# Column-halved final products in the last FFN output pair: `mul`, `whole` and the `by_halves` option of `pair`

A Trainium2 kernel in Tile, reviewed for correctness before it was run.

## The reference

~~~python
import math
import jax, jax.numpy as jnp
from jax import lax
import numpy as np
D_MODEL = 2048
BATCH = 1
SEQ = 256
DEPTH = 1
HEAD_DIM = 128
N_MEM = 256
GRID_W = 64
DIL_PAIRS = ((128, 1), (512, 4), (2048, 16))
A_HEADS_PER_GROUP = 2
A_HEADS = A_HEADS_PER_GROUP * len(DIL_PAIRS)
A_BLOCK = 64
B_Q_HEADS = 6
B_KV_HEADS = 2
B_QBLOCK = 128
ROPE_THETA = 10000.0
C_HEADS = 4
N_BRANCH = 3
REL_BUCKETS = 32
REL_MAX_DIST = 1024
D_FF = -(-8 * D_MODEL // (3 * 256)) * 256
EPS = 1e-6
NEG = -1e30
A_W = A_HEADS * HEAD_DIM
A_OUT_W = A_HEADS_PER_GROUP * HEAD_DIM
B_QW = B_Q_HEADS * HEAD_DIM
B_KVW = B_KV_HEADS * HEAD_DIM
C_W = C_HEADS * HEAD_DIM
IN_SPLITS = (A_W, A_W, A_W, B_QW, B_KVW, B_KVW, C_W, N_BRANCH * D_MODEL)
IN_W = sum(IN_SPLITS)
kernel_name = "hybrid_gated_dilated_gqa_mem_encoder"
def rms_norm(x, g):
    xf = x.astype(jnp.float32)
    y = xf * lax.rsqrt(jnp.mean(xf * xf, axis=-1, keepdims=True) + EPS)
    return (y * g.astype(jnp.float32)).astype(x.dtype)
def split_heads(t, h):
    return t.reshape(t.shape[0], t.shape[1], h, HEAD_DIM)
def t5_bucket(rel):
    nb = REL_BUCKETS // 2
    ret = jnp.where(rel > 0, nb, 0)
    n = jnp.abs(rel)
    max_exact = nb // 2
    large = max_exact + (jnp.log(jnp.maximum(n, 1).astype(jnp.float32) / max_exact)
                         / math.log(REL_MAX_DIST / max_exact) * (nb - max_exact)).astype(jnp.int32)
    large = jnp.minimum(large, nb - 1)
    return ret + jnp.where(n < max_exact, n, large)
def dilated_group(q, k, v, bias_tab, window, dil):
    b, s, h, dh = q.shape
    L = s // dil
    radius = window // (2 * dil)
    n = b * dil
    def to_res(t):
        return t.reshape(b, L, dil, h, dh).transpose(0, 2, 1, 3, 4).reshape(n, L, h, dh)
    qr, kr, vr = to_res(q), to_res(k), to_res(v)
    nb = -(-L // A_BLOCK)
    lp = nb * A_BLOCK
    side = -(-radius // A_BLOCK)
    pad = side * A_BLOCK
    wk = (2 * side + 1) * A_BLOCK
    qb = jnp.pad(qr, ((0, 0), (0, lp - L), (0, 0), (0, 0))).reshape(n, nb, A_BLOCK, h, dh)
    def band(t):
        tp = jnp.pad(t, ((0, 0), (pad, lp - L + pad), (0, 0), (0, 0))).reshape(n, nb + 2 * side, A_BLOCK, h, dh)
        return jnp.concatenate([tp[:, i:i + nb] for i in range(2 * side + 1)], axis=2)
    kb, vb = band(kr), band(vr)
    rel = (jnp.arange(wk) - pad)[None, :] - jnp.arange(A_BLOCK)[:, None]
    bias = bias_tab[t5_bucket(rel * dil)].transpose(2, 0, 1).astype(jnp.float32)
    k_pos = jnp.arange(nb)[:, None] * A_BLOCK - pad + jnp.arange(wk)[None, :]
    valid = (jnp.abs(rel) <= radius)[None] & ((k_pos >= 0) & (k_pos < L))[:, None, :]
    sc = jnp.einsum('nbqhd,nbkhd->nbhqk', qb, kb, preferred_element_type=jnp.float32) / math.sqrt(dh)
    sc = jnp.where(valid[None, :, None], sc + bias[None, None], NEG)
    m = jnp.max(sc, axis=-1, keepdims=True)
    p = jnp.exp(sc - m)
    l = jnp.sum(p, axis=-1, keepdims=True)
    o = jnp.einsum('nbhqk,nbkhd->nbqhd', p, vb.astype(jnp.float32))
    o = o / l[..., 0].transpose(0, 1, 3, 2)[..., None]
    lse = (m + jnp.log(l))[..., 0].transpose(0, 1, 3, 2)
    o = o.reshape(n, lp, h, dh)[:, :L]
    lse = lse.reshape(n, lp, h)[:, :L]
    o = o.reshape(b, dil, L, h, dh).transpose(0, 2, 1, 3, 4).reshape(b, s, h, dh)
    lse = lse.reshape(b, dil, L, h).transpose(0, 2, 1, 3).reshape(b, s, h)
    return o, lse
def axial_rope_tables(s):
    rows = s // GRID_W
    r = jnp.repeat(jnp.arange(rows), GRID_W).astype(jnp.float32)
    c = jnp.tile(jnp.arange(GRID_W), rows).astype(jnp.float32)
    nf = HEAD_DIM // 4
    inv = ROPE_THETA ** (-jnp.arange(nf, dtype=jnp.float32) / nf)
    ang = jnp.concatenate([r[:, None] * inv, c[:, None] * inv], axis=-1)
    return jnp.cos(ang), jnp.sin(ang)
def apply_rope(x, cos, sin):
    b, s, h, dh = x.shape
    xf = x.astype(jnp.float32).reshape(b, s, h, dh // 2, 2)
    x0, x1 = xf[..., 0], xf[..., 1]
    c, sn = cos[None, :, None, :], sin[None, :, None, :]
    out = jnp.stack([x0 * c - x1 * sn, x0 * sn + x1 * c], axis=-1)
    return out.reshape(b, s, h, dh).astype(x.dtype)
def gqa_blocks(q, k, v):
    b, s, hq, dh = q.shape
    g = hq // B_KV_HEADS
    nblk = s // B_QBLOCK
    qb = q.reshape(b, nblk, B_QBLOCK, B_KV_HEADS, g, dh).transpose(1, 0, 2, 3, 4, 5)
    def one_block(qq):
        sc = jnp.einsum('bqkgd,bskd->bkgqs', qq, k, preferred_element_type=jnp.float32) / math.sqrt(dh)
        p = jax.nn.softmax(sc, axis=-1)
        return jnp.einsum('bkgqs,bskd->bqkgd', p, v.astype(jnp.float32)).astype(q.dtype)
    o = lax.map(one_block, qb)
    return o.transpose(1, 0, 2, 3, 4, 5).reshape(b, s, hq * dh)
def setup_inputs(seed: int = 0) -> dict:
    key = jax.random.key(seed)
    ks = jax.random.split(key, 24)
    f32 = jnp.float32
    def w(k, shape, fan_in):
        return jax.random.normal(k, shape, f32) * (fan_in ** -0.5)
    def gain(k, shape):
        return 1.0 + 0.05 * jax.random.normal(k, shape, f32)
    Dp = DEPTH
    return {
        "x": jax.random.normal(ks[0], (BATCH, SEQ, D_MODEL), f32),
        "mem": jax.random.normal(ks[1], (BATCH, N_MEM, D_MODEL), f32),
        "rel_bias": 0.5 * jax.random.normal(ks[2], (REL_BUCKETS, A_HEADS), f32),
        "g_mix": gain(ks[3], (Dp, D_MODEL)),
        "w_in": w(ks[4], (Dp, D_MODEL, IN_W), D_MODEL),
        "g_qa": gain(ks[5], (Dp, HEAD_DIM)),
        "g_ka": gain(ks[6], (Dp, HEAD_DIM)),
        "g_qb": gain(ks[7], (Dp, HEAD_DIM)),
        "g_kb": gain(ks[8], (Dp, HEAD_DIM)),
        "g_mem": gain(ks[9], (Dp, D_MODEL)),
        "w_mem_kv": w(ks[10], (Dp, D_MODEL, 2 * C_W), D_MODEL),
        "g_qc": gain(ks[11], (Dp, HEAD_DIM)),
        "g_kc": gain(ks[12], (Dp, HEAD_DIM)),
        "w_br_a": w(ks[13], (Dp, A_OUT_W, D_MODEL), A_OUT_W),
        "w_br_b": w(ks[14], (Dp, B_QW, D_MODEL), B_QW),
        "w_br_c": w(ks[15], (Dp, C_W, D_MODEL), C_W),
        "w_o": w(ks[16], (Dp, D_MODEL, D_MODEL), D_MODEL),
        "g_ffn": gain(ks[17], (Dp, D_MODEL)),
        "w_ffn_in": w(ks[18], (Dp, D_MODEL, 2 * D_FF), D_MODEL),
        "w_ffn_out": w(ks[19], (Dp, D_FF, D_MODEL), D_FF),
    }
def reference(x, mem, rel_bias, g_mix, w_in, g_qa, g_ka, g_qb, g_kb, g_mem, w_mem_kv,
              g_qc, g_kc, w_br_a, w_br_b, w_br_c, w_o, g_ffn, w_ffn_in, w_ffn_out):
    b, s, _ = x.shape
    cos, sin = axial_rope_tables(s)
    offs = np.cumsum((0,) + IN_SPLITS)
    for layer in range(DEPTH):
        h = rms_norm(x, g_mix[layer])
        proj = h @ w_in[layer]
        qa, ka, va, qb, kb, vb, qc, gt = [proj[..., offs[i]:offs[i + 1]] for i in range(len(IN_SPLITS))]
        qa = rms_norm(split_heads(qa, A_HEADS), g_qa[layer])
        ka = rms_norm(split_heads(ka, A_HEADS), g_ka[layer])
        va = split_heads(va, A_HEADS)
        outs, lses = [], []
        for gi, (win, dil) in enumerate(DIL_PAIRS):
            sl = slice(gi * A_HEADS_PER_GROUP, (gi + 1) * A_HEADS_PER_GROUP)
            o, lse = dilated_group(qa[:, :, sl], ka[:, :, sl], va[:, :, sl], rel_bias[:, sl], win, dil)
            outs.append(o)
            lses.append(lse)
        wgt = jax.nn.softmax(jnp.stack(lses), axis=0)
        oa = jnp.sum(wgt[..., None] * jnp.stack(outs), axis=0).reshape(b, s, A_OUT_W).astype(x.dtype)
        qb = apply_rope(rms_norm(split_heads(qb, B_Q_HEADS), g_qb[layer]), cos, sin)
        kb = apply_rope(rms_norm(split_heads(kb, B_KV_HEADS), g_kb[layer]), cos, sin)
        ob = gqa_blocks(qb, kb, split_heads(vb, B_KV_HEADS))
        mkv = rms_norm(mem, g_mem[layer]) @ w_mem_kv[layer]
        kc = rms_norm(split_heads(mkv[..., :C_W], C_HEADS), g_kc[layer])
        vc = split_heads(mkv[..., C_W:], C_HEADS)
        qc = rms_norm(split_heads(qc, C_HEADS), g_qc[layer])
        sc = jnp.einsum('bqhd,bmhd->bhqm', qc, kc, preferred_element_type=jnp.float32) / math.sqrt(HEAD_DIM)
        pc = jax.nn.softmax(sc, axis=-1)
        oc = jnp.einsum('bhqm,bmhd->bqhd', pc, vc.astype(jnp.float32)).reshape(b, s, C_W).astype(x.dtype)
        gates = jax.nn.sigmoid(gt.astype(jnp.float32)).reshape(b, s, N_BRANCH, D_MODEL)
        merged = (gates[:, :, 0] * (oa @ w_br_a[layer]).astype(jnp.float32)
                  + gates[:, :, 1] * (ob @ w_br_b[layer]).astype(jnp.float32)
                  + gates[:, :, 2] * (oc @ w_br_c[layer]).astype(jnp.float32)).astype(x.dtype)
        x = x + merged @ w_o[layer]
        hf = rms_norm(x, g_ffn[layer]) @ w_ffn_in[layer]
        x = x + (jax.nn.silu(hf[..., :D_FF]) * hf[..., D_FF:]) @ w_ffn_out[layer]
    return x
_drawn_inputs = setup_inputs
def setup_inputs(seed=0):
    import zlib
    import numpy as np
    out = dict(_drawn_inputs(seed))
    spreads = {}
    factors = {'g_mix': 6.194,
     'g_qa': 8.0,
     'g_ka': 8.0,
     'g_qb': 8.0,
     'g_kb': 8.0,
     'g_mem': 8.0,
     'g_qc': 8.0,
     'g_kc': 8.0,
     'g_ffn': 8.0}
    for name, (base, spread) in spreads.items():
        noise = np.random.default_rng([zlib.crc32(name.encode()), seed]).standard_normal(out[name].shape)
        drawn = base * np.exp(spread * noise) if base else spread * noise
        out[name] = __import__('jax').numpy.asarray(drawn.astype(out[name].dtype))
    for name, factor in factors.items():
        out[name] = (out[name] * factor).astype(out[name].dtype)
    return out
~~~

## The kernel before

This version passed the check below.

Parts that the change does not touch are left out, as marked.

~~~python
import math
from contextlib import ExitStack
import numpy as np
import concourse.bass as bass
import concourse.tile as tile
from concourse import mybir
from concourse.masks import make_identity
from concourse._compat import with_exitstack
F32 = mybir.dt.float32
F32R = mybir.dt.float32r
I32 = mybir.dt.int32
AF = mybir.ActivationFunctionType
ALU = mybir.AluOpType
AX = mybir.AxisListType
P = 128
S = 256
T = S // P
D = 2048
KT = D // P
HD = 128
DFF = 5632
NC = 512
KF = DFF // P
PK = 2
AHEAD = 4
HEAD_GAINS = ("qa", "ka", "qb", "kb", "qc", "kc")
HEAD_LAG, SM_LAG, EVAC_LAG, PV_LAG = 5, 6, 3, 2
EPS = 1e-6
SCALE = 1.0 / math.sqrt(HD)
NEG = -1e30
A_HEADS, B_HEADS, B_KV, C_HEADS = 6, 6, 2, 4
DILS = ((64, 1), (64, 4), (64, 16))
BUCKETS, MAX_DIST = 32, 1024
GRID_W, THETA = 64, 10000.0
RELS = 2 * S - 1
_OFF = {"qa": 0, "ka": 6, "va": 12, "qb": 18, "kb": 24, "vb": 26, "qc": 28}
SLOTS = [(s[:2], int(s[2])) for s in """
    qc0 qc1 qc2 qc3  kb0 qb0 qb1 qb2  kb1 qb3 qb4 vb0  qb5 vb1 va0 va2
    ka0 ka2 ka4 qa0  qa2 qa4 ka1 ka3  ka5 qa1 qa3 qa5  va4 va1 va3 va5""".split()]
MEM_SLOTS = [("kc", _i) for _i in range(4)] + [("vc", _i) for _i in range(4)]
STEPS_GATE = [
# ... lines 42 to 44 left out
STEPS_O = ("l0 X0 . r0 W0 . P0 Y0 . Q0 .", "Z0 D2 H0 D3 d2 D6 d3 D7 D4 D5", "d6 d7 d4 d5")
STEPS_O2 = ("l0 X0 . r0 W0 . P0 Y0 . Q0 .", "Z0 D2 H0 D3 d2 D4 D5 d3 D6 D7", "d4 d5 d6 d7")
STEPS_FFN0 = ("l0 l1 X0 X1 . r0 W0 . r1 W1 . P0 P1 . Y0 Q0 Q1 Y1", "Z0 Z1 D6 H0 D7 H1 D4 D5", "d6 d7 d4 d5")
STEPS_FFN = ("l0 l1 X0 X1 . r0 W0 r1 W1 P0 P1 . Y0 Y1 . Q0 Q1 .", "Z0 Z1 D4 H0 D5 H1 D6 D7", "d4 d5 d6 d7")
STEPS_LAST = ("l0 l1 X0 X1 . r0 W0 . r1 W1 . P0 P1 . Y0 Q0 Q1 Y1", "Z0 Z1 H0 H1 D4 D5", "d4 d5")
STEPS_LAST2 = ("l0 l1 X0 X1 . r0 W0 r1 W1 P0 P1 . Y0 Q0 Q1 Y1", "Z0 Z1 D4 H0 D5 H1 d4 d5", "")
class InOrder:
# ... lines 52 to 68 left out
    def follow(self, ins):
        if self.on:
            last = self.before.get(ins.ins.engine)
            if last is not None:
                self.tc.add_manual_dep(ins.ins, last, mybir.DependencyInfo(mybir.DependencyClass.NoSync,
# ... lines 74 to 77 left out
def encoder_block(ctx: ExitStack, tc: tile.TileContext, a: dict, out: bass.AP):
    nc = InOrder(tc)
    const = ctx.enter_context(tc.tile_pool(name="const", bufs=1))
    small = ctx.enter_context(tc.tile_pool(name="small", bufs=4))
    wp = ctx.enter_context(tc.tile_pool(name="wp", bufs=4))
    rp = ctx.enter_context(tc.tile_pool(name="rp", bufs=6, side="right"))
    big = ctx.enter_context(tc.tile_pool(name="big", bufs=11, side="right"))
    mid = ctx.enter_context(tc.tile_pool(name="mid", bufs=5, side="right"))
    dram = ctx.enter_context(tc.tile_pool(name="dram", bufs=1, space=bass.MemoryType.DRAM))
    heads = ExitStack()
    early = heads.enter_context(tc.tile_pool(name="early", bufs=1))
    small.tile([P, 16], F32, name="fill", bufs=1)
    psum = ctx.enter_context(tc.tile_pool(name="psum", bufs=4, space=bass.MemoryType.PSUM))
    def s8(shape, name, dt=F32R, pool=None):
        return (pool or big).tile(shape, dt, name=name, tag="s8")
    def s4(shape, name, dt=F32):
        return mid.tile(shape, dt, name=name, tag="s4")
    def bank(name, tag="at"):
        return psum.tile([P, NC], F32, name=name, tag=tag, bufs=2 if tag in ("c1", "tp") else 4)
    def split(hi, lo, src, scale=None):
        if scale is None:
            nc.scalar.activation(hi, src, AF.Copy)
# ... lines 100 to 103 left out
    def root_of(v, shape, to):
        y = small.tile(shape, F32, name="rs_y")
        h = small.tile(shape, I32, name="rs_h")
        nc.follow(nc.vector.tensor_scalar(h, v.bitcast(I32), 1, None, op0=ALU.logical_shift_right))
        nc.follow(nc.vector.tensor_scalar(y.bitcast(I32), h, -1.0, float(0x5F3759DF), op0=ALU.mult, op1=ALU.add))
        for _ in range(3):
            yield 1
            t = small.tile(shape, F32, name="rs_t")
            y2 = small.tile(shape, F32, name="rs_y")
# ... lines 113 to 122 left out
    def row_scale(ss, r):
        v = small.tile([P, T], F32, name="rs_v")
# ... lines 125 to 162 left out
    def load(src, k0, nk, parts=1, between=None):
        place = free.pop(0)
        raw = place[0].tile([P, PK, NC], F32, name=place[1], bufs=1)
# ... lines 166 to 175 left out
    def product(src, lhs, nk, head=(), beside={}):
# ... lines 177 to 179 left out
        while k0 < nk:
            n = head[0] if head else min(PK, nk - k0)
            head = head[1:]
            if k0 in beside:
                start(beside[k0])
            lhs(k0)
            raw = load(src, k0, n)
            hi = wp.tile([P, PK, NC], F32R, name="whi", bufs=4)
            lo = wp.tile([P, PK, NC], F32R, name="wlo", bufs=4)
            split(hi[:, :n], lo[:, :n], raw[:, :n])
            release(raw)
            for i in range(n):
                k = k0 + i
                xh, xl = lhs(k)
                for t in range(T):
                    c = slice(t * P, (t + 1) * P)
                    nc.tensor.matmul(ps[t], lhsT=xh[:, c], rhs=hi[:, i], start=(k == 0), stop=False)
                    nc.tensor.matmul(ps[t], lhsT=xh[:, c], rhs=lo[:, i], start=False, stop=False)
                    nc.tensor.matmul(ps[t], lhsT=xl[:, c], rhs=hi[:, i], start=False, stop=(k == nk - 1))
                tick()
            k0 += n
        return ps
    def load_T(src, g, tag):
        tiles = [s8([P, 4, 2, S], tag) for _ in range(KT // 4)]
        raws, fetched, have = {}, set(), set()
        def get(k, fetch=False, n=2):
# ... lines 206 to 208 left out
            if k0 not in raws:
                raws[k0] = early.tile([P, 2, S], F32, name="rawT", bufs=4)
            if not fetched.intersection(ks):
                nc.sync.dma_start(out=raws[k0][:, ks[0] - k0:ks[0] - k0 + n],
                                  in_=src[k0 // 2].rearrange("p (k s) -> p k s", s=S)[:, ks[0] - k0:ks[0] - k0 + n])
            fetched.update(ks)
            if not fetch:
                for i in ks:
                    if i not in have:
                        have.add(i)
                        split(tl[:, i % 4, 0], tl[:, i % 4, 1], raws[k0][:, i - k0], g[:, i:i + 1])
            return tl[:, k % 4, 0], tl[:, k % 4, 1]
        get.tiles = tiles
        return get
    known = set()
    def row_sums(src, r, pace, name):
        ss = small.tile([P, T, 2], F32, name="rss", bufs=1)
        for t in range(T):
            for h in range(2):
                rows = s4([P, D // 2], "rows")
                nc.sync.dma_start(out=rows, in_=src[t * P:(t + 1) * P, h * (D // 2):(h + 1) * (D // 2)])
                yield pace
                nc.scalar.activation(rows, rows, AF.Square, accum_out=ss[:, t, h:h + 1])
        sr = small.tile([P, T], F32, name="ss", bufs=1)
# ... lines 233 to 235 left out
        known.add(name)
    def transposed(src, dst, g=None, lag=1, also=None):
        full = None
        for h in range(2):
# ... lines 240 to 242 left out
            for k in range(2):
                for t in range(T):
                    nc.tensor.transpose(tp[:, k * S + t * P:k * S + (t + 1) * P],
                                        src[t][:, (2 * h + k) * P:(2 * h + k + 1) * P], ident)
            if g is None:
                d = dst(2 * h, 2)
                split(d[0], d[1], tp.rearrange("p (k s) -> p k s", s=S))
            else:
                for k in range(2):
                    d = dst(2 * h + k, 1)
                    split(d[0], d[1], tp[:, k * S:(k + 1) * S], g(2 * h + k))
            if also is not None:
                if full is None:
                    full = s4([P, 2, 4, P], "ffull")
                to, of = full[:, :, 2 * h:2 * h + 2], tp.rearrange("p (k t s) -> p k t s", t=T, s=P)
                if g is None:
                    nc.scalar.activation(to, of, AF.Copy)
                else:
                    for k in range(2):
                        nc.scalar.activation(to[:, k], of[:, k], AF.Copy, scale=g(2 * h + k))
        if also is not None:
            token_sums(full, also)
    def token_sums(full, to):
        raw = s4([P, 2, 4, P], "fraw")
        nc.vector.tensor_sub(raw[:, :, :2], full[:, :, :2], full[:, :, 1::2])
        nc.vector.tensor_sub(raw[:, :, 2], raw[:, :, 1], full[:, :, 0])
        nc.vector.tensor_add(raw[:, :, 3], raw[:, :, 2], full[:, :, 2])
        split(to[:, :, 0], to[:, :, 1], raw)
    gT = const.tile([P, 3, KT], F32, name="gT")
    nc.scalar.dma_start(out=gT, in_=a["g_rows"])
    ident = const.tile([P, P], F32, name="ident")
    make_identity(tc.nc, ident)
    idle = bank("idle", "tp")
    for _ in range(8):
        nc.tensor.matmul(idle[:, :P], lhsT=ident, rhs=ident, start=True, stop=True)
    two = const.tile([P, 2], F32, name="two")
    nc.vector.memset(two[:, :1], 1.0)
    nc.scalar.activation(two[:, 1:], two[:, :1], AF.Copy)
    gh = early.tile([P, 6, HD], F32, name="gh")
    rope = early.tile([P, 2, T, HD // 2], F32, name="rope")
    turns = early.tile([P, 2, 2, T, HD], F32, name="turns")
    relb = const.tile([P, A_HEADS], F32, name="relb")
    def constants():
        v = a["g_heads"]
        nc.sync.dma_start(out=gh, in_=bass.AP(tensor=v.tensor, offset=v.offset, ap=[[0, P], [HD, 6], [1, HD]]))
        yield 1
        nc.sync.dma_start(out=rope, in_=a["rope"])
# ... lines 290 to 292 left out
        for i, name in enumerate(("qb", "kb")):
            g = gh[:, HEAD_GAINS.index(name)].rearrange("p (d c) -> p d c", c=2)
            for c in range(2):
                to = [turns[:, i, w].rearrange("p t (d c) -> p t d c", c=2)[:, :, :, c] for w in range(2)]
                of = [g[:, :, k].unsqueeze(1).broadcast_to([P, T, HD // 2]) for k in (c, 1 - c)]
                nc.vector.tensor_mul(to[0], rope[:, 0], of[0])
                nc.vector.scalar_tensor_tensor(to[1], rope[:, 1], 2.0 * c - 1.0, of[1], op0=ALU.mult, op1=ALU.mult)
    def hold(n, steps):
        yield n
        yield from steps
    def fetch(get, pace):
        for k in range(0, KT, 2):
            get(k)
            yield pace
    bias = []
    def biases():
# ... lines 309 to 311 left out
        for g in range(3):
            oneh, ones = s4([P, NC], "oneh"), s4([P, NC], "ones", F32R)
            nc.sync.dma_start(out=oneh[:64], in_=a["onehot"][:, g])
            yield 3
            nc.scalar.activation(ones[:64], oneh[:64], AF.Copy)
            rep = small.tile([P, P], F32, name="rep", bufs=1)
            reps = small.tile([P, 2, P], F32R, name="reps", bufs=1)
            for i in range(2):
                nc.vector.tensor_copy(rep[:64, 64 * i:64 * i + 64],
                                      relb[:64, 2 * g + i:2 * g + i + 1].to_broadcast([64, 64]))
            ps = bank("bias_ps")
            split(reps[:64, 0], reps[:64, 1], rep[:64])
            for i in range(2):
                nc.tensor.matmul(ps, lhsT=reps[:64, i], rhs=ones[:64], start=(i == 0), stop=(i == 1))
            row = s4([P, RELS], "row")
            nc.scalar.activation(row, ps[:, :RELS], AF.Copy)
            flat = dram.tile([P, RELS], F32, name=f"flat{g}")
            nc.sync.dma_start(out=flat, in_=row)
            yield 2
            for i in range(2):
                for h in range(2):
                    nc.sync.dma_start(out=tiles[i][64 * h:64 * h + 64, g],
                                      in_=bass.AP(tensor=flat.tensor,
                                                  offset=flat.offset + 64 * i * RELS + S - 1 - P * (T - 1) - 64 * h,
                                                  ap=[[RELS - 1, 64], [P, T], [1, S]]))
            yield 1
    count, more = [0], []
    def halves(*srcs, each=None):
        count[0] += 1
        pool, n = (more[0], 1) if more and count[0] % 5 == 0 else (wp, 4)
        hi = pool.tile([P, PK, NC], F32R, name="whi", bufs=n)
        lo = pool.tile([P, PK, NC], F32R, name="wlo", bufs=n)
        n = 0
        for v in srcs:
            v = v.unsqueeze(1) if len(v.shape) == 2 else v
            o = slice(n, n + v.shape[1])
            if each:
                low(0)
                each(n)
            nc.follow(nc.scalar.activation(hi[:, o], v, AF.Copy))
            due.append((lo[:, o], v, hi[:, o].bitcast(F32)))
            n += v.shape[1]
        return hi, lo
    due, last_kind = [], [""]
    def low(n):
        while len(due) > n:
            nc.follow(nc.vector.tensor_sub(*due.pop(0)))
    def pair(src, lhs, lists, done, doubles=(), forms=None, operand=None, fresh="", early=False):
        lists = [l.split() for l in lists]
        order = sum(lists, [])
        nd, wholes = len(doubles), {c: sum(o[0] == c for o in order) for c in "dD"}
        left = {"Y": 2 * nd + 2 * wholes["d"], "X": 6 * nd, "V": 2 * nd + 2 * wholes["d"],
                "W": 4 * nd + 2 * wholes["D"], "Q": 2 * wholes["D"]}
        if not early:
            left["X"] += left.pop("V")
        ends = "YV" if early else "YX", "WQ"
        stops = {"X": [left["X"] - n * nd for n in (2, 4, 6)], "W": [left["W"] - 2 * nd]}
        ps, raws, seen, ended = {}, {}, {}, set()
        tags = "at", "c1" if more else "tp"
        def new(b):
            ps[b] = bank("mm" + b, tags[b in "WQ"])
            return ps[b]
        def mul(b, st, hi, lo, lo_last=False):
            first = b not in ps
            to = new(b) if first else ps[b]
            left[b] -= 1
            stop = left[b] == 0 or nd > 0 and left[b] in stops.get(b, ())
            terms = [(st[0], hi), (st[0], lo), (st[1], hi)]
            if lo_last:
                terms[1:] = terms[:0:-1]
            for i, (x, w) in enumerate(terms):
                nc.tensor.matmul(to, lhsT=x, rhs=w, start=first and i == 0, stop=stop and i == 2,
                                 skip_group_check=nd > 0)
        def at(k, t):
            h, l = lhs(k)
            return h[:, t * P:(t + 1) * P], l[:, t * P:(t + 1) * P]
        def ending():
            for c, (a, b) in enumerate(ends):
                if left[a] == left[b] == 0 and c not in ended:
                    ended.add(c)
                    with tc.high_priority():
                        done(c, [ps[a], ps[b]])
        def whole(u, c):
            def ready():
                last_kind[0] = ""
                parts = 2 if operand and u + c == 0 else 1
                if operand and c == 0:
                    operand(2 * u, True, 3 - parts)
                raw = load((src(u, c),), 0, PK, parts, lambda k: operand(k, True, 1))
                if parts == 2:
                    pass
                elif operand and c == 0:
                    operand(2 * u)
                elif operand and 2 * u + 2 < KT:
                    operand(2 * u + 2, True)
                hi, lo = halves(*(raw[:, k] for k in range(PK)) if parts == 2 else (raw,),
                                each=(lambda k: operand(k, False, 1)) if parts == 2 else None)
                release(raw)
                def products():
                    for i in range(2 * T):
                        t, k = (i % T, i // T) if parts == 2 else (i // 2, i % 2)
                        mul(ends[c][t], at(2 * u + k, t), hi[:, k], lo[:, k], parts == 2)
                    ending()
                return products
            return ready
        def begin(m):
            j = doubles[m][0]
            t1 = load((src(j, 1),), 0, PK)
            raws[m] = {"b11": load((src(j, 0),), 0, PK), "t": t1}
            nc.gpsimd.dma_start(out=t1.rearrange("p k n -> p (k n)"), in_=src(j, 0), accum_op=ALU.add)
        def begin2(m):
            j = doubles[m][1]
            raws[m].update({"b22": load((src(j, 1),), 0, PK), "b21": load((src(j, 0),), 0, PK)})
        def wake(b, hi):
            if b in fresh:
                nc.tensor.matmul(ps[b], lhsT=hi[:, 0, :P], rhs=hi[:, 0], start=True, stop=True)
        def phase_end(kind, hi):
            seen[kind] = seen.get(kind, 0) + 1
            if seen[kind] < nd:
                return
            with tc.high_priority():
                if early and kind == "Q":
                    u = s4([P, NC], "u")
                    nc.follow(nc.scalar.activation(u, ps["X"], AF.Copy))
                    nc.follow(nc.vector.tensor_add(ps["V"], ps["V"], u))
                elif kind == "X":
                    new("Y")
                    wake("Y", hi)
                    nc.follow(nc.scalar.activation(ps["Y"], ps["X"], AF.Copy))
                elif kind == "W":
                    raws["m5"] = s4([P, NC], "m5")
                    nc.follow(nc.scalar.activation(raws["m5"], ps["W"], AF.Copy))
                elif kind == "P":
                    nc.follow(nc.vector.tensor_sub(ps["W"], raws["m5"], ps["X"]))
                if kind == "Q":
                    new("Q")
                    wake("Q", hi)
                    nc.follow(nc.vector.tensor_sub(ps["Q"], raws["m5"], ps["X"]))
        def seventh(kind, m):
            of = {"X": "b11", "W": "t", "Y": "b21", "P": "t", "Z": "b22", "Q": "b11", "H": "b21"}[kind]
            bk = {"P": "X", "Q": "X", "H": ends[0][1], "Z": "W"}.get(kind, kind)
            needs = {"Y": "X", "P": "X", "Z": "P", "Q": "P", "H": "Q"}
            def ready():
                r = raws[m]
                raw = r[of]
                if kind in "PQH" and last_kind[0] == {"P": "W", "Q": "X", "H": "Y"}[kind] + str(m):
                    low(0)
                last_kind[0] = kind + str(m)
# ... lines 460 to 463 left out
                elif kind == "H":
                    nc.follow(nc.vector.tensor_add(raw, r["t"], raw))
                hi, lo = halves(raw)
                for n in {"Q": ["b11"], "Z": ["b22"], "H": ["t", "b21"]}.get(kind, ()):
                    release(r.pop(n))
                def products():
                    assert kind not in needs or seen.get(needs[kind], 0) == nd, (kind, seen)
                    assert kind != "Z" or seen["W"] == nd
                    for i in range(2):
                        j, jj = (2 * v + i for v in doubles[m])
                        st = {"X": lambda: at(j, 0), "Y": lambda: at(jj, 0), "H": lambda: at(jj, 1),
                              "W": lambda: forms(m, i, 0), "P": lambda: forms(m, i, 1),
                              "Z": lambda: forms(m, i, 2), "Q": lambda: forms(m, i, 3)}[kind]()
                        mul(bk, st, hi[:, i], lo[:, i])
                    phase_end(kind, hi)
                    ending()
                return products
            return ready
        def step(o):
# ... lines 483 to 489 left out
            return seventh(kind, n)
        return [[step(o) for o in l] for l in lists]
    def run(pairs, ahead):
        nc.on = True
        def steps():
            tail = []
            for front, back, end in pairs:
                for s in front:
                    if s is not None:
                        yield s
                    elif tail:
# ... lines 501 to 516 left out
        for products in waiting:
            products()
            tick()
        nc.on = False
    whole_k = lambda n: ("", " ".join(d + str(u) for u in range(n) for d in "dD"), "")
    block_pair = lambda w, n: lambda u, c: w[n + c][u]
    headT, V = {}, {}
    s2 = heads.enter_context(tc.tile_pool(name="s2", bufs=16))
    def take_slots(ps, slots, r, name="x"):
        n = sum(s[0][0] != "v" for s in slots)
        if n:
            y = s4([P, T, 4, HD], "y")
            sq = s4([P, T, 4, HD], "sq")
            ss = small.tile([P, T, 4], F32, name="hss")
            with tc.high_priority():
                for t in range(T):
                    src = ps[t][:, :n * HD].rearrange("p (n d) -> p n d", d=HD)
                    nc.scalar.activation(sq[:, t, :n], src, AF.Square)
                    nc.scalar.activation(y[:, t, :n], src, AF.Copy)
                nc.vector.tensor_reduce(ss[:, :, :n], sq[:, :, :n], axis=AX.X, op=ALU.add)
        if name not in known:
            yield EVAC_LAG
        while name not in known:
            yield None
        with tc.high_priority():
            for i in range(n, len(slots)):
                v = s2.tile([P, 2, T, HD], F32R, name="V", tag="s2")
# ... lines 544 to 546 left out
        if n:
            yield EVAC_LAG
            v = small.tile([P, T, 4], F32, name="hv")
            f = small.tile([P, T, 4], F32, name="hf")
# ... lines 551 to 561 left out
            while j < n:
                m = 1
                while j + m < n and slots[j + m][0] == slots[j][0]:
                    m += 1
                if turned:
# ... lines 567 to 582 left out
        if n:
            yield HEAD_LAG
            for j in range(n):
                tp = bank("hT")
                for t in range(T):
                    nc.tensor.transpose(tp[:, t * P:(t + 1) * P], y[:, t, j], ident)
                hT = s2.tile([P, 2, S], F32R, name="headT", tag="s2")
                with tc.high_priority():
                    split(hT[:, 0], hT[:, 1], tp[:, :S])
                headT[slots[j]] = hT
                if j % 2 and j < n - 1:
                    yield 1
        yield 2
        run_jobs()
    def attend(qs, ks, vs, bias, kt):
        g = len(qs)
        pr = s8([P, T, 3, S], "pr", F32)
        mx = small.tile([P, T], F32, name="mx")
# ... lines 601 to 616 left out
        nm = small.tile([P, T], F32, name="nm")
        nc.vector.tensor_scalar(nm, mx, -scale, None, op0=ALU.mult)
        den = small.tile([P, T], F32, name="den")
# ... lines 620 to 623 left out
        inv = small.tile([P, T], F32, name="inv")
# ... lines 625 to 662 left out
    scales = const.tile([P, 3, 2, T], F32, name="scales")
# ... lines 664 to 666 left out
    def beginning():
        start(hold(6, row_sums(a["mem"], r_m, 3, "mem")))
        start(hold(10, constants()))
        start(hold(5, fetch(xT, 2)))
        yield pair(block_pair(a["w_mem"], 0), memT, whole_k(KT // 2),
                   lambda c, r: start(take_slots(r, MEM_SLOTS[4 * c:4 * c + 4], r_m, "mem")), operand=memT)
    run(beginning(), 3)
    oT = [s8([P, 4, 2, S], f"oT{i}") for i in range(3)]
# ... lines 675 to 680 left out
    mg = [s8([P, D], f"mg{t}", F32) for t in range(T)]
    form_room = lambda n: [s8([P, 2, 2, 4, P], "forms") for _ in range(n)]
    gforms = []
    def gate_forms():
        yield 4
        gforms.extend(form_room(2))
        for g in range(2):
            full = s4([P, 2, 4, P], "ffull")
            hi, lo = (xT.tiles[g][:, :, i].rearrange("p (h i) s -> p h i s", i=2).bitcast(F32) for i in range(2))
            nc.vector.tensor_add(full.rearrange("p i (h t) s -> p h i (t s)", t=T), hi, lo)
            yield 2
            token_sums(full, gforms[g])
            yield 4
    for j in range(2):
        if j:
            start(gate_forms())
        n0 = j * NC
        gp = product(a["w_gate"][j], xT, KT)
        sg = s4([P, T, NC], "sg")
        for t in range(T):
            nc.scalar.activation(sg[:, t], gp[t], AF.Sigmoid, scale=r_x[:, 0, t:t + 1])
        bp = product(a["w_br"][j][:1], ol, 2)
        for t in range(T):
            nc.vector.tensor_mul(mg[t][:, n0:n0 + NC], bp[t], sg[:, t])
    finish()
    heads.close()
    more.append(ctx.enter_context(tc.tile_pool(name="more", bufs=1)))
    spare.append(ctx.enter_context(tc.tile_pool(name="spare", bufs=1)))
# ... lines 709 to 714 left out
    tail = ctx.enter_context(tc.tile_pool(name="tail", bufs=4))
    both = s8([P, 2, PK, NC], "both", F32, tail)
    free.extend((Part(both[:, i]), f"both{i}") for i in range(2))
    home = lambda n: big if n == 3 else tail
    mT, x1T, x, room = {}, [], [], []
    ss1 = const.tile([P, T, 4], F32, name="ss1")
    by_room = lambda tiles: lambda m, i, f: (tiles()[m][:, i, 0, (f + 1) % 4], tiles()[m][:, i, 1, (f + 1) % 4])
    TWO = (0, 1), (2, 3)
    def merging():
        nth = 0
        for b, (g0, k0, k1) in enumerate(((0, 0, 2), (8, 2, 6), (4, 6, 12))):
            for j in (0, 2) if b else (2,):
                sg, br = {}, {}
                def gates(c, r, j=j, b=b, sg=sg, br=br):
                    sg[c] = s4([P, T, NC], "sg")
                    for t in range(T):
                        nc.scalar.activation(sg[c][:, t], r[t], AF.Sigmoid, scale=r_x[:, 0, t:t + 1])
                    if c in br:
                        merge(c, [br[c][:, t] for t in range(T)], j, b, sg)
                def branch(c, r, j=j, b=b, sg=sg, br=br):
                    if c in sg:
                        return merge(c, r, j, b, sg)
                    br[c] = s4([P, T, NC], "br")
                    for t in range(T):
                        nc.scalar.activation(br[c][:, t], r[t], AF.Copy)
                def merge(c, r, j, b, sg):
                    n0 = (j + c) * NC
                    for t in range(T):
                        nc.vector.tensor_mul(sg[c][:, t] if b else mg[t][:, n0:n0 + NC], r[t], sg[c][:, t])
                    def later():
                        yield 1
                        for t in range(T):
                            m = mg[t][:, n0:n0 + NC]
                            nc.vector.tensor_add(m, m, sg[c][:, t])
                        if b == 2:
                            to = mT[j + c] = s8([P, 2, 4, S], "mT", pool=home(j + c))
                            if j + c == 0:
                                room.extend(form_room(1))
                            yield 4
                            yield from transposed([mg[t][:, n0:n0 + NC] for t in range(T)],
                                                  lambda k, n: (to[:, 0, k:k + n], to[:, 1, k:k + n]),
                                                  lag=2, also=room[0] if j + c == 0 else None)
                    if b:
                        start(urgent(later()))
                front, back, end = pair(block_pair(a["w_gate"], g0 + j), xT, STEPS_GATE[min(nth, 2)], gates, TWO,
                                        by_room(lambda: gforms), early=nth == 0, fresh="Y" if nth < 2 else "")
                n = (k1 - k0) // 2
                of_br = pair(lambda u, c, j=j, k0=k0: a["w_br"][j + c][k0 // PK + u], lambda k, k0=k0: ol(k0 + k),
                             ("", " ".join(o + str(u) for o in ("dD" if nth else "Dd") for u in range(n)), ""), branch)[1]
                yield (front, back + of_br, end) if nth else (front, back, end + of_br)
                nth += 1
    x1l = lambda k: (x1T[k // 4][:, 0, k % 4], x1T[k // 4][:, 1, k % 4])
    def projecting():
# ... lines 768 to 776 left out
        def root():
            yield 4
            ssr = small.tile([P, T], F32, name="ss", bufs=1)
            nc.follow(nc.vector.tensor_reduce(ssr, ss1, axis=AX.X, op=ALU.add))
            yield from row_scale(ssr, r_f)
        for n in (0, 2):
            def add(c, r, n=n):
                xc = [x[t][:, (n + c) * NC:(n + c + 1) * NC] for t in range(T)]
                for t in range(T):
                    nc.vector.tensor_add(xc[t], r[t], xc[t])
                ended.append(n + c)
                last = len(ended) == 4
                def later():
                    yield 1
                    sq = s4([P, T, NC], "sq")
                    for t in range(T):
                        nc.scalar.activation(sq[:, t], xc[t], AF.Square, accum_out=ss1[:, t, n + c:n + c + 1])
                    if last:
                        start(urgent(root()))
                    yield 2
                    if not x1T:
                        x1T.extend(s8([P, 2, 4, S], "x1T") for _ in range(4))
                        room.extend(form_room(3))
                    yield from transposed(xc, lambda k, m: (x1T[n + c][:, 0, k], x1T[n + c][:, 1, k]),
                                          lambda k: gT[:, 2, 4 * (n + c) + k:4 * (n + c) + k + 1], 2,
                                          also=room[2 + n + c] if n == 0 else None)
                start(urgent(later()))
            yield pair(block_pair(a["w_o"], n), mTl, STEPS_O2 if n else STEPS_O, add, TWO[:1], by_room(lambda: room))
    def store(t, o):
        nc.sync.dma_start(out=out[t * P:(t + 1) * P, o], in_=x[t][:, o])
        yield 1
    def feeding():
        for c0, c1 in ((0, 4), (4, 8), (8, KF // 4)):
            hT = {}
            last = c1 == KF // 4
            hTl = lambda k, hT=hT: (hT[k // 4][:, 0, k % 4], hT[k // 4][:, 1, k % 4])
            for n in range(c0, c1):
                av = []
                def hidden(c, v, av=av, n=n - c0, hT=hT):
                    if c == 1:
                        av.append(s4([P, T, NC], "av"))
                        for t in range(T):
                            nc.scalar.activation(av[0][:, t], v[t], AF.Silu, scale=r_f[:, 0, t:t + 1])
                        return
                    for t in range(T):
                        nc.vector.tensor_mul(av[0][:, t], av[0][:, t], v[t])
                    def later():
                        tl = hT[n] = s8([P, 2, 4, S], "hT", pool=home(n))
                        yield 3
                        yield from transposed([av[0][:, t] for t in range(T)],
                                              lambda k, m: (tl[:, 0, k:k + m], tl[:, 1, k:k + m]), lag=2,
                                              also=room[n] if n < 2 else None)
                    start(urgent(later()))
                yield pair(lambda u, c, n=n: a["w_ffn"][n][2 * u + 1 - c], x1l, STEPS_FFN if n else STEPS_FFN0, hidden,
                           TWO, by_room(lambda: room[2:]))
            pairs = (STEPS_LAST, STEPS_LAST2) if last else (STEPS_FFN, STEPS_FFN)
            for n in (0, 2):
                def output(c, r, n=n, last=last):
                    final = last and n == 2 and c == 0
                    w = NC // 2 if final else NC
                    for t in range(T):
                        for h in range(NC // w):
                            o = slice((n + c) * NC + h * w, (n + c) * NC + (h + 1) * w)
                            nc.vector.scalar_tensor_tensor(x[t][:, o], r[t][:, h * w:(h + 1) * w],
                                                           r_f[:, 0, t:t + 1], x[t][:, o],
                                                           op0=ALU.mult, op1=ALU.add)
                            if last:
                                start(hold(1 if n else 4, store(t, o)))
                yield pair(lambda u, c, n=n, c0=c0: a["w_ffn_out"][n + c][2 * c0 + u], hTl, pairs[n // 2], output,
                           TWO, by_room(lambda: room))
    def everything():
        for stage in (merging, projecting, feeding):
            yield from stage()
    run(everything(), 4)
    finish()
def _bucket(rel):
    nb = BUCKETS // 2
    n = abs(rel)
    me = nb // 2
    if n < me:
        b = n
    else:
        b = min(nb - 1, me + int(math.log(n / me) / math.log(MAX_DIST / me) * (nb - me)))
    return b + (nb if rel > 0 else 0)
def _onehot():
    m = np.zeros((64, 3, NC), np.float32)
    for g, (radius, dil) in enumerate(DILS):
        for i in range(RELS):
            rel = i - (S - 1)
            ok = rel % dil == 0 and abs(rel // dil) <= radius
            m[_bucket(rel) if ok else BUCKETS, g, i] = 1.0
    return m
def _rope():
    rows = S // GRID_W
    r = np.repeat(np.arange(rows), GRID_W).astype(np.float32)
    c = np.tile(np.arange(GRID_W), rows).astype(np.float32)
    nf = HD // 4
    inv = (np.float64(THETA) ** (-np.arange(nf, dtype=np.float32) / np.float32(nf)).astype(np.float64)).astype(np.float32)
    ang = np.concatenate([r[:, None] * inv, c[:, None] * inv], -1).astype(np.float64)
    t = np.stack([np.cos(ang), np.sin(ang)]).astype(np.float32)
    return t.reshape(2, T, P, HD // 2).transpose(2, 0, 1, 3)
def _blocks(w):
    k, n = w.shape
    return w.reshape(k // P // PK, PK, P, n // NC, NC).transpose(3, 0, 2, 1, 4).reshape(n // NC, -1, P, PK * NC)
def _pairs(v, w):
    return np.stack([v, w], 2).reshape(v.shape[0], -1, *v.shape[2:])
def _layout(i):
    w_in = i["w_in"][0]
    cols = np.concatenate([np.arange(P) + P * (_OFF[n] + j) for n, j in SLOTS])
    by_k = lambda v: v[0].reshape(KT, P).T
    toks = lambda v: v[0].T.reshape(KT // 2, 2, P, S).transpose(0, 2, 1, 3).reshape(KT // 2, P, 2 * S)
    f = i["w_ffn_in"][0]
    d = {
# ... lines 890 to 892 left out
        "rel_bias": i["rel_bias"],
        "w_qkv": _blocks(w_in[:, cols]), "w_gate": _blocks(w_in[:, 32 * P:]),
        "w_mem": _blocks(i["w_mem_kv"][0]),
        "w_br": _blocks(np.concatenate([i["w_br_a"][0], i["w_br_c"][0], i["w_br_b"][0]])),
# ... lines 897 to 902 left out
def kernel(**inputs):
    import concourse.bacc as _bacc
    from concourse.bass_utils import run_bass_kernel_spmd as _run
    inputs = {n: np.asarray(v) for n, v in inputs.items()}
    nc = _bacc.Bacc("TRN2", target_bir_lowering=False, num_devices=1, dynamic_dma_scratch_size=4096)
    arrays, aps = {}, {}
    for name, v in _layout(inputs).items():
        v = np.ascontiguousarray(v)
        arrays[f"in_{name}"] = v
        aps[name] = nc.dram_tensor(f"in_{name}", v.shape, mybir.dt.from_np(v.dtype), kind="ExternalInput").ap()
    out = nc.dram_tensor("out_0", (S, D), F32, kind="ExternalOutput").ap()
# ... lines 914 to 918 left out
~~~

## The change

The last FFN output pair ends with products into the bank of the second token tile, which the closing residual update already reads in two column halves. The change issues the final two products for that bank as 256-column halves, finishing the left half over both k tiles before starting the right half. `mul` gains a `cols` argument for this. A new `by_halves` option turns it on only for the last pair (`last and n == 2`), so the end of the kernel can drain in smaller pieces.

~~~diff
--- before.py
+++ after.py
@@ -355,9 +355,9 @@
     due, last_kind = [], [""]
     def low(n):
         while len(due) > n:
             nc.follow(nc.vector.tensor_sub(*due.pop(0)))
-    def pair(src, lhs, lists, done, doubles=(), forms=None, operand=None, fresh="", early=False):
+    def pair(src, lhs, lists, done, doubles=(), forms=None, operand=None, fresh="", early=False, by_halves=False):
         lists = [l.split() for l in lists]
         order = sum(lists, [])
         nd, wholes = len(doubles), {c: sum(o[0] == c for o in order) for c in "dD"}
         left = {"Y": 2 * nd + 2 * wholes["d"], "X": 6 * nd, "V": 2 * nd + 2 * wholes["d"],
@@ -370,18 +370,18 @@
         tags = "at", "c1" if more else "tp"
         def new(b):
             ps[b] = bank("mm" + b, tags[b in "WQ"])
             return ps[b]
-        def mul(b, st, hi, lo, lo_last=False):
+        def mul(b, st, hi, lo, lo_last=False, cols=slice(0, NC)):
             first = b not in ps
             to = new(b) if first else ps[b]
-            left[b] -= 1
-            stop = left[b] == 0 or nd > 0 and left[b] in stops.get(b, ())
+            left[b] -= cols.stop == NC
+            stop = left[b] - (cols.stop < NC) == 0 or nd > 0 and left[b] in stops.get(b, ())
             terms = [(st[0], hi), (st[0], lo), (st[1], hi)]
             if lo_last:
                 terms[1:] = terms[:0:-1]
             for i, (x, w) in enumerate(terms):
-                nc.tensor.matmul(to, lhsT=x, rhs=w, start=first and i == 0, stop=stop and i == 2,
+                nc.tensor.matmul(to[:, cols], lhsT=x, rhs=w[:, cols], start=first and i == 0, stop=stop and i == 2,
                                  skip_group_check=nd > 0)
         def at(k, t):
             h, l = lhs(k)
             return h[:, t * P:(t + 1) * P], l[:, t * P:(t + 1) * P]
@@ -407,11 +407,17 @@
                 hi, lo = halves(*(raw[:, k] for k in range(PK)) if parts == 2 else (raw,),
                                 each=(lambda k: operand(k, False, 1)) if parts == 2 else None)
                 release(raw)
                 def products():
+                    halved = by_halves and c == 0 and left[ends[0][1]] == 2
                     for i in range(2 * T):
                         t, k = (i % T, i // T) if parts == 2 else (i // 2, i % 2)
-                        mul(ends[c][t], at(2 * u + k, t), hi[:, k], lo[:, k], parts == 2)
+                        st = at(2 * u + k, t)
+                        if not (halved and t):
+                            mul(ends[c][t], st, hi[:, k], lo[:, k], parts == 2)
+                    for i in range(4 * halved):
+                        st, k = at(2 * u + i % 2, 1), i % 2
+                        mul(ends[0][1], st, hi[:, k], lo[:, k], cols=slice(i // 2 * NC // 2, (i // 2 + 1) * NC // 2))
                     ending()
                 return products
             return ready
         def begin(m):
@@ -842,9 +848,9 @@
                                                            op0=ALU.mult, op1=ALU.add)
                             if last:
                                 start(hold(1 if n else 4, store(t, o)))
                 yield pair(lambda u, c, n=n, c0=c0: a["w_ffn_out"][n + c][2 * c0 + u], hTl, pairs[n // 2], output,
-                           TWO, by_room(lambda: room))
+                           TWO, by_room(lambda: room), by_halves=last and n == 2)
     def everything():
         for stage in (merging, projecting, feeding):
             yield from stage()
     run(everything(), 4)
~~~

## The check

The check is the build for the chip, then a run in the instruction-level simulator with its race detector on. The run must end, and the outputs must be finite and agree with the reference within bounds. The ways it can end:

A. it passes
B. a data race: two accesses to the same memory (SBUF, PSUM or DRAM) that nothing orders, a PSUM bank conflict among them
C. a semaphore race: a wait that different increments can meet, or an increment or clear that is not ordered with a wait and can change what the wait sees
D. deadlock or hang: instructions wait on each other for ever, whether the build finds the cycle, the simulator stops, or the run times out
E. NaN or inf turns up in an output or on the way
F. wrong values: finite, but they differ from the reference by more than the check allows
G. a read of memory that was never written or still holds another tile's data, or an access out of bounds
H. the build refuses the kernel: no space, an operand or instruction that the hardware rules do not allow, or a check of the builder such as low-precision accumulation
I. the chip stops the program with an error

## The review, before the run

**When the new path fires.** With `early=False`, `ends` is `"YX", "WQ"`, so `ends[0][1]` is X and belongs to t = 1. `STEPS_LAST2` has `nd` = 2 and two `d` steps. X therefore starts at 6·2 + 2·2 + 2·2 = 20, and `stops["X"]` is [16, 12, 8].
- X0/X1, P0/P1, Q0/Q1 and H0/H1 each take 4, leaving 4. `d4` leaves 2, so `halved` is true only in `d5`.
- Other pairs pass `by_halves=False`, so `range(4 * halved)` is empty and the old loop is unchanged.

**Coverage in `d5`.** `parts` is 1 because `operand` is None. The first loop does Y for k = 0, 1 and skips t = 1.
- The second loop gives (k0, 0:256), (k1, 0:256), (k0, 256:512), (k1, 256:512). `i // 2 * NC // 2` parses as `(i // 2) * NC // 2`, which is 0 or 256.
- `at(2 * u + i % 2, 1)` takes the stationary columns of t = 1, and `hi[:, k]`, `lo[:, k]` match that k.
- Each column gets the same six terms in the same order as before, so the sums do not change.

**Counter.** `left[b] -= cols.stop == NC` leaves 2, 2, 1, 0. `ending()` then sees Y = X = 0 and calls `done` once.

**Least trusted place: the stop flag.** The left half calls `mul` twice with `left` = 2. `left[b] - (cols.stop < NC) == 0` is 1 == 0 both times, and 2 is not in `stops`. The left half therefore never gets `stop=True`; only (k1, 256:512) does. The formula fits a k-outer order, but the loop is half-outer.
- On the chip this has no effect: the Trainium skill, "PSUM — Partial Sum Buffer", says the last-matmul flag acts like no flag.
- The group checker is told to stand aside by `skip_group_check=nd > 0`.
- The passing version already reads an unstopped group. In the `early` gate pair, `nc.vector.tensor_add(ps["V"], ps["V"], u)` runs at the end of phase Q. The H products still owe V four counts and `stops` has no V entry, so a read of an unstopped group is accepted with `skip_group_check=nd > 0` set.
- The bank's last matmul still carries a stop, and no later matmul uses it.

**Accumulate bits.** X's first matmul covered all 512 columns with `start=True`. The half-width matmuls use `start=False` because X is in `ps`, so they accumulate and clear nothing.

**PSUM bank conflict.** `output` reads `r[t][:, h * w:(h + 1) * w]` with w = 256, so VectorE could read the left half while TensorE writes the right half of the same bank. All four `mul` calls are traced before `ending()`, and X is one tile whose accesses are ordered by bank.
- `transposed` already relies on this: with `g` set, it fills both halves of `tp` by transposes and then reads `tp[:, k * S:(k + 1) * S]` one half at a time. That passes the race detector.
- The likely cost is only a lost overlap.

**Operands and legality.** `to[:, cols]` slices a PSUM tile as `ps[:, :RELS]` does elsewhere. `w[:, cols]` slices a [P, NC] view; 256 float32r columns are contiguous and stay inside one bank. Existing calls use the default `slice(0, NC)`.

**Slots and lifetimes.** No tile, tag or `bufs` count changes. `hi` and `lo` gain more readers within the same step. The matmuls remain after the same low-part subtractions, because `products` runs where it did before. No new wait cycle appears, and semaphores remain generated.

**Uninitialised reads.** Both halves of X were written before `d5`, and both receive both k products before `done`.

**Chances.** A 0.91, B 0.03, C 0.005, D 0.01, E 0.005, F 0.01, G 0.01, H 0.015, I 0.005.

Forecast: A

## The result

The version passed the check. It also gave the right result on a Trainium2 chip.

## An earlier try

An earlier version of this change gave wrong values:

~~~text
output 0 (1, 256, 2048): relative error 1.065e-01 (under 2e-2 is asked for); farthest at (0, 186, 1124): -51.094696044921875 for 13.389603614807129
~~~

From that version to this one:

~~~diff
--- before.py
+++ after.py
@@ -350,19 +350,19 @@
                 each(n)
             nc.follow(nc.scalar.activation(hi[:, o], v, AF.Copy))
             due.append((lo[:, o], v, hi[:, o].bitcast(F32)))
             n += v.shape[1]
         return hi, lo
     due, last_kind = [], [""]
     def low(n):
         while len(due) > n:
             nc.follow(nc.vector.tensor_sub(*due.pop(0)))
-    def pair(src, lhs, lists, done, doubles=(), forms=None, operand=None, fresh="", early=False, ending_in=0):
+    def pair(src, lhs, lists, done, doubles=(), forms=None, operand=None, fresh="", early=False, by_halves=False):
         lists = [l.split() for l in lists]
         order = sum(lists, [])
         nd, wholes = len(doubles), {c: sum(o[0] == c for o in order) for c in "dD"}
         left = {"Y": 2 * nd + 2 * wholes["d"], "X": 6 * nd, "V": 2 * nd + 2 * wholes["d"],
                 "W": 4 * nd + 2 * wholes["D"], "Q": 2 * wholes["D"]}
         if not early:
             left["X"] += left.pop("V")
         ends = "YV" if early else "YX", "WQ"
         stops = {"X": [left["X"] - n * nd for n in (2, 4, 6)], "W": [left["W"] - 2 * nd]}
@@ -402,27 +402,27 @@
                     pass
                 elif operand and c == 0:
                     operand(2 * u)
                 elif operand and 2 * u + 2 < KT:
                     operand(2 * u + 2, True)
                 hi, lo = halves(*(raw[:, k] for k in range(PK)) if parts == 2 else (raw,),
                                 each=(lambda k: operand(k, False, 1)) if parts == 2 else None)
                 release(raw)
                 def products():
+                    halved = by_halves and c == 0 and left[ends[0][1]] == 2
                     for i in range(2 * T):
                         t, k = (i % T, i // T) if parts == 2 else (i // 2, i % 2)
-                        if ending_in and t == T - 1 and left[ends[c][t]] <= 2 and c == 0:
-                            continue
-                        mul(ends[c][t], at(2 * u + k, t), hi[:, k], lo[:, k], parts == 2)
-                    b = ends[0][1]
-                    for i in range(left[b] * ending_in if c == 0 and left[b] <= 2 else 0):
-                        o = slice(i // 2 * NC // 2, (i // 2 + 1) * NC // 2)
-                        mul(b, at(2 * u + i % 2, 1), hi[:, i % 2], lo[:, i % 2], cols=o)
+                        st = at(2 * u + k, t)
+                        if not (halved and t):
+                            mul(ends[c][t], st, hi[:, k], lo[:, k], parts == 2)
+                    for i in range(4 * halved):
+                        st, k = at(2 * u + i % 2, 1), i % 2
+                        mul(ends[0][1], st, hi[:, k], lo[:, k], cols=slice(i // 2 * NC // 2, (i // 2 + 1) * NC // 2))
                     ending()
                 return products
             return ready
         def begin(m):
             j = doubles[m][0]
             t1 = load((src(j, 1),), 0, PK)
             raws[m] = {"b11": load((src(j, 0),), 0, PK), "t": t1}
             nc.gpsimd.dma_start(out=t1.rearrange("p k n -> p (k n)"), in_=src(j, 0), accum_op=ALU.add)
         def begin2(m):
@@ -843,19 +843,19 @@
                     for t in range(T):
                         for h in range(NC // w):
                             o = slice((n + c) * NC + h * w, (n + c) * NC + (h + 1) * w)
                             nc.vector.scalar_tensor_tensor(x[t][:, o], r[t][:, h * w:(h + 1) * w],
                                                            r_f[:, 0, t:t + 1], x[t][:, o],
                                                            op0=ALU.mult, op1=ALU.add)
                             if last:
                                 start(hold(1 if n else 4, store(t, o)))
                 yield pair(lambda u, c, n=n, c0=c0: a["w_ffn_out"][n + c][2 * c0 + u], hTl, pairs[n // 2], output,
-                           TWO, by_room(lambda: room), ending_in=2 * (last and n == 2))
+                           TWO, by_room(lambda: room), by_halves=last and n == 2)
     def everything():
         for stage in (merging, projecting, feeding):
             yield from stage()
     run(everything(), 4)
     finish()
 def _bucket(rel):
     nb = BUCKETS // 2
     n = abs(rel)
     me = nb // 2
~~~

## Which parts matter

Each of these was run through the same check:

- the change without its part at lines 383 to 383 (from `nc.tensor.matmul(to, lhsT=x, rhs=w, start=first and i == 0, stop=stop `) of the kernel before: gave wrong values ("output 0 (1, 256, 2048): relative error 7.528e-02 (under 2e-2 is asked for); farthest at (0, 247, 1400): -95.10887908935547 for -47.13065719604492")

## Why

The change moves the last two products of bank X (token tile t = 1) from two full-width calls to four half-width calls. Its values need every pair of k tile and column to be added exactly once, in the right step.

**The step.** In `STEPS_LAST2`, X starts at 20. The X, P, Q and H steps take 16, leaving 4 for `d4` and `d5`. `halved = by_halves and c == 0 and left[ends[0][1]] == 2` is evaluated once, before any product of the step. It reads 4 in `d4` and 2 in `d5`, so only `d5` is halved. That one value governs both the skip `if not (halved and t)` and `range(4 * halved)`, so the two cannot disagree.

**The earlier try decides this.** It tested the counter again at each place.
- In `d4` the first loop saw 4 and then 3, so it issued both t = 1 products and left 2.
- After that loop, `left[b] * ending_in if c == 0 and left[b] <= 2 else 0` gave 4, so `d4`'s products were added a second time in halves and the counter fell to 0.
- In `d5` the first loop skipped t = 1, because 0 is at most 2, and the range was 0 · 2 = 0. `d5`'s share never reached X.

Y still owed 2 after `d4`, so `ending()` did not fire early. `done` ran after `d5` with a bank that held `d4` twice and `d5` not at all. That bank feeds rows 128 to 255 and columns 1024 to 1535. The reported farthest element, (186, 1124), lies inside.

**The column slice.** The run without the changed matmul line is the second decider. There `mul` still counts by `cols` but writes all 512 columns, so the four calls add `d5`'s two products twice. Its farthest element, (247, 1400), lies in the same block. An excess of one step's share gave 7.528e-02. One share too many and another missing gave 1.065e-01. The ratio is about 1.41, near √2, as expected if the two shares are similar in size and unrelated.

**The counter.** `left[b] -= cols.stop == NC` counts, of the half-width calls, only those on the right half, so X goes 2, 2, 1, 0 and `ending()` calls `done` once, after all four calls. Counting both halves would have taken X below zero and `left[a] == left[b] == 0` would not hold at the end (not run).

**Accumulation and stop.** X's first matmul covered the whole bank with `start=True`; the half-width ones pass `start=False` and add. A start on a half would clear the bits of the whole bank, as the Trainium skill's page "PSUM — Partial Sum Buffer" says (not run). With this loop order no left-half call in `d5` gets `stop=True`: 2 − 1 is not 0 in either of its calls. The build and simulator accepted that, with `skip_group_check=nd > 0` set.

**Reads by halves.** `output` reads `r[t][:, h * w:(h + 1) * w]` with w = 256. Those reads are traced after all four calls, and dependencies within one PSUM tile are kept by bank. The race detector found nothing.

**Not settled.** No run shows whether anything became faster; with dependencies kept by bank, the left-half read should wait for the right-half matmuls, and no run timed this. The stop arithmetic and the group check were not varied alone.

## On a chip

Here the chip run also gave the right result, which closes the value question for that run, including the left half, whose half-width calls carry no stop flag. The race detector, whose findings include PSUM bank conflicts, reported no meeting of VectorE's half-bank read with TensorE's write in the same bank, which the skill's PSUM page says raises an error on hardware. Whether the halves save time rests on nothing shown.

## The review in hindsight

The forecast was right. The step that decided it is "`d4` leaves 2, so `halved` is true only in `d5`", together with the counter sequence "2, 2, 1, 0". That is exactly the place where the earlier try went wrong: it tested the counter after `d4`'s own products had lowered it, so it fired one step too early.

The coverage list of four (k, column) pairs is the other load-bearing check. It covers the fault of the run without the slice, where each half call wrote the full bank.

The review gave the stop flag as the place of least trust. It read the flag correctly, noting that the left half's calls in `d5` never get it, and gave sound grounds for it to be harmless. The runs show that the values hinged on the step trigger and the slice, both of which the review had closed.

## What to carry to other kernels

When a special case for the last step is triggered by a running counter, work out the counter's value at the instant of the test, in the step before as well as in the last one. Decide once before the loop lowers it, and let that one value govern both what is skipped and what is issued instead. When a product is split by columns, list every (k, column) pair and check that each reaches the accumulator once; a full-width write under the bookkeeping of two halves adds the product twice, and here the only sign of it was wrong values. Compare the block of rows and columns holding the worst element with the bank that feeds it.
